# A change to a kernel

A Trainium2 kernel in raw Bass. Each change is traced through the code before it is run; then its result is given, and at the end why.

## The inputs

From the reference program:

~~~python
D_MODEL = 2048
BATCH = 1
SEQ = 256
DEPTH = 2
CHUNK = 64
N_META = 16
N_MIXERS = 2
N_MLA = (DEPTH + N_MIXERS - 1) // N_MIXERS
N_LRU = DEPTH // N_MIXERS
MLA_HEADS = 16
Q_LORA = 512
KV_LORA = 512
QK_NOPE = 128
QK_ROPE = 64
V_HEAD = 128
ROPE_THETA = 10000.0
Q_BLOCK = 128
D_RNN = D_MODEL
RNN_BLOCKS = 16
RNN_BW = D_RNN // RNN_BLOCKS
CONV_W = 4
LRU_C = 8.0
D_FF = -(-8 * D_MODEL // (3 * 256)) * 256
RMS_EPS = 1e-6
NEG_BIG = -1e30
HEAD_DIM = 64
HALF_DIM = HEAD_DIM // 2
N_MIXERS_2 = 4
N_HEADS_PER_MIXER = 8
MIX_WIDTH = N_MIXERS_2 * N_HEADS_PER_MIXER * HEAD_DIM
IN_COLS = 4 * MIX_WIDTH + N_HEADS_PER_MIXER
N_QK_NORMED = 3
DILATED_SEGMENTS = ((128, 1), (512, 4), (2048, 16))
MOBA_BLOCK = 256
MOBA_TOPK = 3
MOBA_Q_CHUNK = 64
NEG = -1e30
SCALE = HEAD_DIM ** -0.5
_drawn_inputs = setup_inputs
def setup_inputs(seed=0):
    out = dict(first_inputs(seed))
    for name, value in second_inputs(seed + 1).items():
        if name != "x":
            out[name + "_2"] = value
    return out
def setup_inputs(seed=0):
    import zlib
    import numpy as np
    out = dict(_drawn_inputs(seed))
    spreads = {}
    factors = {'norm_mix': 4.079,
     'mla_q_norm': 8.0,
     'mla_kv_norm': 8.0,
     'lru_b_gate_a': 8.0,
     'lru_b_gate_x': 8.0,
     'norm_gain_2': 4.891,
     'q_norm_gain_2': 8.0,
     'k_norm_gain_2': 8.0}
    for name, (base, spread) in spreads.items():
        noise = np.random.default_rng([zlib.crc32(name.encode()), seed]).standard_normal(out[name].shape)
        drawn = base * np.exp(spread * noise) if base else spread * noise
        out[name] = __import__('jax').numpy.asarray(drawn.astype(out[name].dtype))
    for name, factor in factors.items():
        out[name] = (out[name] * factor).astype(out[name].dtype)
    return out
~~~

## The kernel

This version passes the check below. Parts that the changes do not touch are left out, as marked.

~~~python
from contextlib import ExitStack
import concourse.bass as bass
import numpy as np
from concourse import mybir
F32 = mybir.dt.float32
F32R = mybir.dt.float32r
ALU = mybir.AluOpType
ACT = mybir.ActivationFunctionType
X = mybir.AxisListType.X
P = 128
D = 2048
KD = D // P
META = 16
SEQ = 256
# ... lines 15 to 24 left out
QK = NOPE + ROPE
VH = 128
# ... lines 27 to 32 left out
HD = 64
MIX = 2048
SCALE2 = HD ** -0.5
# ... lines 36 to 39 left out
UQ = 2 * QK
# ... lines 41 to 60 left out
def constant_tables():
    at, n = table_columns()
    out = np.zeros((P, n), np.float32)
    p = np.arange(P)
    def put(name, value):
        out[:, at[name][0]:at[name][1]] = value
    put("ident", np.eye(P))
    put("ones", 1.0)
    put("pairs", p[:, None] // HD == p[None, :] // HD)
    put("swap", p[:, None] == (p[None, :] // HD) * HD + (p[None, :] % HD + HD // 2) % HD)
    inv = np.float32(1.0) / (np.float32(10000.0) ** (np.arange(0, HD, 2, dtype=np.float32) / np.float32(HD)))
    ang = np.arange(T, dtype=np.float32)[:, None] * inv[None, :].astype(np.float32)
    row = p % HD % (HD // 2)
    sign = np.where(p % HD < HD // 2, -1.0, 1.0)
    put("cos", np.cos(ang).T[row])
    put("sin", np.sin(ang).T[row] * sign[:, None])
    chunk = np.where(np.arange(T) < META, 0, 1 + (np.arange(T) - META) // CHUNK)
    masks = np.zeros((P, MS), np.float32)
    for q0, at_key, keys in QT:
        masks[:, at_key:at_key + keys] = np.where(chunk[None, :keys] <= chunk[np.minimum(q0 + p, T - 1)][:, None], 0.0, NEG)
    put("mla_mask", masks)
    def two_tiles(f):
        return np.concatenate([f(p[:, None], p[None, :]), f(P + p[:, None], np.arange(2 * P)[None, :])], 1)
    def dilated(q, k):
        d = q - k
        count = ((d >= 0) & (d <= 128)) * 1 + ((d >= 0) & (d % 4 == 0)) + ((d >= 0) & (d % 16 == 0))
        return np.where(count > 0, np.log(np.maximum(count, 1)), NEG)
    put("dil_mask", two_tiles(dilated))
    put("causal", two_tiles(lambda q, k: np.where(k <= q, 0.0, NEG)))
    k = p[:, None]
    put("stick", np.concatenate([k < np.arange(2 * P)[None, :], k < p[None, :]], 1))
    put("after", p[:, None] > p[None, :])
# ... lines 93 to 99 stand in the diff
    with ExitStack() as ctx:
        sems = {}
        def sem(name):
            sems[name] = ctx.enter_context(nc.semaphore(name))
            return sems[name]
        def sb(name, shape, dt=F32, stack=ctx):
            return stack.enter_context(nc.sbuf_tensor(name, shape, dt))
# ... lines 107 to 110 left out
        w_hi = sb("w_hi", [P, 2, SLOT], F32R)
        w_lo = sb("w_lo", [P, 2, SLOT], F32R)
        tab = sb("tab", [P, NT])
# ... lines 114 to 118 left out
        xn = sb("xn", [P, 4, T])
        with ExitStack() as s:
# ... lines 121 to 131 left out
            kn = sb("kn", [P, 2, T], F32, s)
# ... lines 133 to 144 left out
        with ExitStack() as s:
# ... lines 146 to 152 left out
            la = sb("la", [P, 4, T], F32, s)
            lb = sb("lb", [P, 4, T], F32, s)
# ... lines 155 to 163 stand in the diff
            t2 = sb("t2", [P, 4, SEQ], F32, s)
            head_hl = sb("head_hl", [P, 2, 4, SEQ], F32R, s)
# ... lines 166 to 171 left out
            lf = sb("lf", [P, 3, 16], F32, s)
            lf_wide = sb("lf_wide", [P, 2, P], F32, s)
            cum_hi = sb("cum_hi", [P, SEQ], F32R, s)
            cum_lo = sb("cum_lo", [P, SEQ], F32R, s)
# ... lines 176 to 179 left out
            r_tok = sb("r_tok", [P, 2, 8], F32, s)
            cq = xn[:, 2, SEQ:SEQ + 16].rearrange("p (a b) -> p a b", a=2)
        ps = ctx.enter_context(nc.psum_tensor("ps", [P, 8, 512], F32))
        def tb(name, rows=slice(0, P)):
            a, b = TC[name]
            return tab[rows, a:b]
        def vc(name, i=0, n=1):
            if isinstance(i, int):
                return vec[:, VC[name] + i:VC[name] + i + n]
            return vec[:, bass.ds(VC[name] + i, n)]
        landed = [sem(f"landed{i}") for i in range(RAW)]
        first_in = sem("first_in")
        hi_half = sem("hi_half")
        lo_half = sem("lo_half")
        slot_half = sem("slot_half")
# ... lines 195 to 199 left out
        slot_done = sem("slot_done")
        pair_free = [sem("pair0_free"), sem("pair1_free")]
        tables_in = sem("tables_in")
# ... lines 203 to 209 stand in the diff
        acc_folded = sem("acc_folded")
        ln_made = sem("ln_made")
# ... lines 212 to 264 left out
        root_made = sem("root_made")
# ... lines 266 to 276 stand in the diff
        wide_cleared = sem("wide_cleared")
        rows_made = sem("rows_made")
        rows_rounded = sem("rows_rounded")
        sel_made = sem("sel_made")
        cq_summed = sem("cq_summed")
        cq_made = sem("cq_made")
# ... lines 283 to 288 left out
        r_tok_made = sem("r_tok_made")
# ... lines 290 to 320 left out
        def after(place, turns, slots=4, blocks=1):
            return Place(place.n + turns * slots, place.p[0] + turns * blocks, place.p[1] + turns * blocks)
# ... lines 323 to 325 left out
        FT = FH // 256
        FFN = [after(WO, 4), None]
# ... lines 328 to 331 left out
        B2 = after(FFN[1], 2 * (FT + 4))
        UNITS = 8
        LT = 2 * UNITS + 4
# ... lines 335 to 365 left out
        def cols(w, k0, kn, col, n=256):
            v = w.rearrange("(k p) n -> p k n", p=P)[:, k0:k0 + kn, :]
            return v[:, :, col:col + n] if isinstance(col, int) else v[:, :, bass.ds(col, n)]
# ... lines 369 to 374 stand in the diff
            if n == HEAD.n - 1:
# ... lines 376 to 385 left out
            nope, rope = slice(0, 2 * NOPE), slice(2 * NOPE, UQ)
            return [(heads[:, :, :, 0:NOPE], joint(hi, nope), joint(lo, nope)),
                    (heads[:, :, :, NOPE:QK], joint(hi, rope), joint(lo, rope))]
        def chunk_at(t, c):
            return t[:, c, :] if isinstance(c, int) else t[:, bass.ds(c, 1), :].rearrange("p o t -> p (o t)")
# ... lines 391 to 398 stand in the diff
            def load(n, rn, src, kn, width, first=False):
                if not first:
                    sp.wait_ge(lo_made, n - RAW + 1 + 4 * rn)
                sp.dma_start(slot_view(raw, n % RAW, kn, width), src).then_inc(landed[n % RAW], 16)
# ... lines 403 to 406 left out
            def tokens_in(i):
                sp.dma_start(h[:, 4 * i:4 * i + 4, :], xv[:, 4 * i:4 * i + 4, :]).then_inc(x_in[i], 16)
            tokens_in(0)
            sp.dma_start(vec[:], vecs).then_inc(vecs_in, 16)
            sp.dma_start(slot_view(raw, 0, 8, 256)[:, 0:4, :], cols(mla_w_in, 0, 4, 0)).then_inc(first_in, 16)
            sp.dma_start(slot_view(raw, 0, 8, 256)[:, 4:8, :], cols(mla_w_in, 4, 4, 0)).then_inc(landed[0], 16)
# ... lines 413 to 418 left out
            sp.dma_start(tab[:], tables).then_inc(tables_in, 16)
# ... lines 420 to 465 left out
            with sp.Fori(0, 4) as r:
# ... lines 467 to 470 left out
                for x in range(2):
                    load(LRU.n + 6 + x, LRT * r,
                         lru_y_gates[:, bass.ds(2 * r + x, 1), :], 1, WG)
            for half in range(2):
                for i in range(4):
                    load(LWO.n + 4 * half + i, 0, cols(lru_w_o, 8 * half, 8, 256 * i), 8, 256)
# ... lines 477 to 487 stand in the diff
                sp.wait_ge(y2_made, before(u, ROTATED) + 1 + PER_LAYER[ROTATED] * layer)
                for a in range(4):
                    sp.dma_start(t2[32 * a:32 * a + 32, :, :],
# ... lines 491 to 499 stand in the diff
                        unit_slots(layer, u, part)
                with sp.Fori(0, 4) as r:
                    for i in range(4):
                        k0 = KD * layer + 8 * (i // 2)
                        load(B2.n + 8 * UNITS + i, r + LT * layer,
# ... lines 505 to 507 left out
            for r in range(4):
                for x in range(2):
                    sp.wait_ge(pair_free[x], end.p[x] - 3 + r)
                    two = slice(4 * r + 2 * x, 4 * r + 2 * x + 2)
                    sp.dma_start(out_k[:, two, :], h[:, two, META:T]).then_inc(out_done, 16)
            sp.wait_ge(out_done, 8 * 16)
        @block.tensor
        def _(pe):
            def use_slot(n, rn, kn, width, k0, a_hi, a_lo, outs, first, last, moving_weights=False, at_chunk=None,
                         more=None, ahead=None):
                hi, lo = slot_view(w_hi, n % 2, kn, width), slot_view(w_lo, n % 2, kn, width)
                half = 4 if kn == 11 else kn // 2
                for k in range(kn):
                    if k == 0:
                        pe.wait_ge(lo_half, n + 1 + 4 * rn)
                    if k == half:
                        mm.then_inc(slot_half, 1)
                        pe.wait_ge(lo_made, n + 1 + 4 * rn)
                    if at_chunk is not None:
                        at_chunk(k0 + k)
                    x_of = (a_hi[:, k0 + k, :], a_lo[:, k0 + k, :])
                    if ahead is not None and k0 + k < 4:
                        x_of = (ahead[:, 0, k, :], ahead[:, 1, k, :])
                    for out, c in outs:
                        for i, (w, x) in enumerate(((hi, x_of[0]), (hi, x_of[1]), (lo, x_of[0]))):
                            l, r = (x[:, c], w[:, k, :]) if moving_weights else (w[:, k, c], x)
                            mm = pe.matmul(out, l, r, start=first and k == 0 and i == 0,
                                           stop=last and k == kn - 1 and i == 2)
                if more:
                    mm = more()
                mm.then_inc(slot_done, 1)
            def bank(b, n=T, rows=slice(0, P)):
                return ps[rows, b, 0:n]
            def pair_wait(x, count):
# ... lines 542 to 555 stand in the diff
            def turns(place, count, kn, a_hi, a_lo, tokens, at_chunk=None, behind=None, add=0):
                turn(place, add, add, kn, a_hi, a_lo, tokens, at_chunk, behind)
                with pe.Fori(1, count) as r:
                    turn(place, r + add, r + add, kn, a_hi, a_lo, tokens)
            def sum_squares(nm, blocks, tokens, b=4, of=acc):
# ... lines 561 to 565 left out
                pe.matmul(bank(b, tokens), ones[:], of[:, 0, 0:tokens], start=blocks > 2, stop=True).then_inc(ss_made, 1)
# ... lines 567 to 582 left out
            def three_passes(out, w, a, at, rows, first, last):
                for k in rows:
                    for i, (wt, x) in enumerate(((w[0], a[0]), (w[0], a[1]), (w[1], a[0]))):
                        mm = pe.matmul(out, wt[:, k, at:at + P], x[:, k, :], start=first and k == rows[0] and i == 0,
# ... lines 587 to 625 left out
            def turn_values(hs, r):
                if not isinstance(r, int) or hs > 0:
                    pe.wait_ge(mpt_out, hs + 2 * r)
                for x in range(2):
                    pe.wait_ge(vt_out, 2 * hs + x + 1 + 4 * r)
                    for tt in range(3):
                        tn = min(P, T - P * tt)
                        mm = pe.transpose(ps[0:tn, 2 + x, VH * tt:VH * tt + VH], vT[:, x, P * tt:P * tt + tn], tb("ident"))
# ... lines 634 to 720 left out
            def lru_turn(r, at_chunk=None):
                turn(LRU, LRT * r, LRT * r, 8, xh, xl, T, at_chunk,
                     {1: lambda: sum_squares(N_MIX1, 8, T)} if at_chunk else None)
                def gates(x):
# ... lines 725 to 727 left out
                    for c in range(2):
                        pe.wait_ge(xc_ready, 2 * x + c + 1 + 4 * r)
                        for g in range(2):
                            at = slice(W8 + P * (2 * c + g), W8 + P * (2 * c + g + 1))
                            hi, lo = w_hi[:, n % 2, at], w_lo[:, n % 2, at]
                            for i, (w, a) in enumerate(((hi, xc_hi), (hi, xc_lo), (lo, xc_hi))):
                                mm = pe.matmul(bank(4 + 2 * c + g), w, a[:, 2 * x + c, :], start=i == 0, stop=i == 2)
# ... lines 735 to 737 left out
                turn(after(LRU, 1), LRT * r, LRT * r, 8, x_hi[:, :, META:T], x_lo[:, :, META:T], SEQ,
                     more={2: lambda: gates(0), 3: lambda: gates(1)})
# ... lines 740 to 761 left out
            xh2, xl2 = x_hi[:, :, 0:SEQ], x_lo[:, :, 0:SEQ]
            for layer in range(2):
                def scores2(u):
                    m, is_normed, _ = unit_kind(u)
                    if is_normed:
                        pe.wait_ge(qk_made, before(u, NORMED) + 1 + PER_LAYER[NORMED] * layer)
# ... lines 768 to 773 stand in the diff
                        rows = slice(64 * (hd % 2), 64 * (hd % 2) + 64)
                        q, k = qk[rows, hd // 2, :], qk[rows, 2 + hd // 2, :]
                        if m == 1:
                            pe.matmul(ps[:, 4 + hd, 0:256], k[:, 0:P], q, start=True, stop=True)
                            mm = pe.matmul(ps[:, 4 + hd, 256:384], k[:, P:256], q[:, P:256], start=True, stop=True)
# ... lines 779 to 782 left out
                        mm = pe.matmul(low, q[:, 0:P], k[:, 0:P], start=True, stop=not forget)
# ... lines 784 to 786 left out
                        mm = pe.matmul(high, q[:, P:256], k, start=True, stop=not forget)
                        if forget:
                            pe.matmul(high, select, cum_hi[rows, :], start=False, stop=False)
                            mm = pe.matmul(high, select, cum_lo[rows, :], start=False, stop=True)
                    mm.then_inc(s_made, 1)
                def turn_probs2(u):
                    if unit_kind(u)[0] == 1:
                        pe.wait_ge(sp_made, before(u, STICK) + 1 + 2 * layer)
                        for hd in range(4):
# ... lines 796 to 798 left out
                            mm = pe.matmul(ps[:, 4 + hd, 256:384], tb("after"), w[:, 256:384], start=True, stop=True)
                        mm.then_inc(after_made, 1)
                    else:
                        pe.wait_ge(p_made, 2 * (before(u, NORMED) + 1 + PER_LAYER[NORMED] * layer))
                        for hd in range(4):
                            for a in (0, 128, 256):
                                mm = pe.transpose(ps[:, 4 + hd, a:a + P], s2[:, hd, a:a + P], tb("ident"))
                        mm.then_inc(pt_made, 1)
                def values2(u):
                    pe.wait_ge(pt_ready, 2 * (u + 1 + UNITS * layer))
                    for hd in range(4):
# ... lines 810 to 813 left out
                        mm = pe.matmul(out[:, P:256], v2[:, 1, vh], p2[:, hd, 256:384], start=False, stop=True)
                    mm.then_inc(o_made, 1)
                def both_parts(table, first_bank):
                    for x in range(2):
                        for part in range(2):
                            mm = pe.matmul(ps[:, first_bank + x, :], table[:],
# ... lines 820 to 822 left out
                def head_squares(u):
                    if unit_kind(u)[1]:
# ... lines 825 to 827 left out
                        mm = both_parts(pairs_r, 5)
                        mm.then_inc(ss2_made, 1)
                rl = LT * layer
# ... lines 831 to 833 left out
                for u in range(UNITS):
# ... lines 835 to 882 stand in the diff
                    if k % 2 == 0:
# ... lines 884 to 887 left out
                def late_half(x, chunks):
                    n = out_place.n + 2 + x
                    hi, lo = slot_view(w_hi, n % 2, 8, 256), slot_view(w_lo, n % 2, 8, 256)
                    for k in chunks:
                        if k in (8, 12):
                            pe.wait_ge((lo_half, lo_made)[k // 12], n + 1 + 4 * rl)
# ... lines 894 to 897 left out
                        for m in range(2):
                            for i, (w, a) in enumerate(((hi, xh2), (hi, xl2), (lo, xh2))):
                                mm = pe.matmul(bank(2 * x + m, SEQ), w[:, k - 8, P * m:P * m + P], a[:, k, :], start=False,
                                               stop=k == KD - 1 and i == 2)
                        if k == 11:
                            mm.then_inc(slot_half, 1)
                    return mm
                for x in range(2):
                    pair_wait(x, out_place.p[x] + rl)
# ... lines 907 to 912 left out
                late_half(0, (14, 15)).then_inc(slot_done, 1)
                late_half(1, (14, 15)).then_inc(slot_done, 1)
                with pe.Fori(1, 4) as r:
                    turn(out_place, r + rl, r + rl, 8, xh2, xl2, SEQ, ahead=head_hl)
        @block.scalar
        def _(act):
            def hi(n, rn, width, wider=False, between=None):
                act.wait_ge(landed[n % RAW], 16 * (n // RAW + 1) + 16 * rn)
                if n >= 2:
                    act.wait_ge(slot_done if wider else slot_half, n - 1 + 4 * rn)
                for r, h_part, _ in pieces(n, width, 0):
                    e = act.activation(h_part, r, ACT.Copy)
                e.then_inc(hi_half, 1)
                if between:
                    between()
                if n >= 2:
                    act.wait_ge(slot_done, n - 1 + 4 * rn)
# ... lines 930 to 941 left out
            def upper(nm, chunks, to, tokens, sym=0, behind=None):
                for c in range(chunks):
                    act.wait_ge(xn_made, nm.x0 + c + 1 + 16 * sym)
                    act.activation(to[:, c, 0:tokens], xn[:, c % 4, 0:tokens], ACT.Copy).then_inc(xhi_made, 1)
                    if behind:
                        behind(c)
            def split_ahead(src, to):
                for b in range(2):
                    act.activation(to[:, 0, 2 * b:2 * b + 2, :], src[:, 2 * b:2 * b + 2, :], ACT.Copy).then_inc(ahead_hi, 1)
# ... lines 951 to 956 left out
            def turn(place, rn, width, read_out, tail, before_last=None, behind_first=None, rounded=False):
                if not rounded:
                    hi(place.n + 2, rn, width)
                    if before_last:
                        before_last()
                    hi(place.n + 3, rn, width)
                if tail:
                    hi(place.n + 4, rn, tail)
                read_out(0)
                if behind_first:
                    behind_first()
                if tail:
                    hi(place.n + 5, rn, tail)
                read_out(1)
# ... lines 971 to 1239 left out
            def gained_squares(blocks):
                for b in blocks:
                    act.wait_ge(acc_made, N_GAINED.a0 + (b if b >= 2 else 0))
                    for i in range(2):
                        c = 2 * b + i
                        e = act.activation(sq[:, b % 2, i, 0:SEQ], h[:, c, META:T], ACT.Square, scale=vc("norm_final", c))
                    e.then_inc(sq_made, 1)
            hi(B2.n + 2, 0, W8)
            gained_squares(range(4))
            hi(B2.n + 3, 0, W8)
# ... lines 1250 to 1258 stand in the diff
                        act.wait_ge(mean_made, 1)
                        act.activation(r_final, ps[:, 4, 0:SEQ], ACT.Ln, bias=EPS, scale=1.0 / D).then_inc(ln_made, 1)
# ... lines 1261 to 1281 left out
                def turned(u):
# ... lines 1283 to 1285 left out
                    else:
                        act.wait_ge(pt_made, before(u, NORMED) + 1 + PER_LAYER[NORMED] * layer)
                        act.activation(p2[:, 0:2, :], ps[:, 4:6, 0:384], ACT.Copy).then_inc(pt_ready, 1)
                for u in range(UNITS):
# ... lines 1290 to 1292 left out
                    def queries_keys(x):
                        act.wait_ge(slot_done, n + x + 3 + 4 * rl)
# ... lines 1295 to 1297 left out
                        if x == 1:
                            act.wait_ge(pair_free[1], B2.p[1] + 2 * u + 1 + rl)
                            act.activation(head_hl[:, 0, :, :], t1[:], ACT.Copy).then_inc(sq2_hi, 1)
                    turn(after(B2, 2 * u), rl, W8, queries_keys if is_normed else nothing, W8,
                         before_last=(lambda: exps2(u - 1)) if u > 0 else None,
                         behind_first=token_factors if u == 0 else None, rounded=u == 0 and layer == 0)
# ... lines 1304 to 1310 stand in the diff
                            act.activation(lf[:, 1, :], lf[:, 1, :], ACT.Ln, bias=1.0).then_inc(f_act, 1)
# ... lines 1312 to 1316 left out
                    def values_gates(x):
                        act.wait_ge(slot_done, n + 4 + x + 3 + 4 * rl)
# ... lines 1319 to 1324 stand in the diff
                            if u == UNITS - 1:
                                act.wait_ge(slot_done, n + 8 + 4 * rl)
                                split(yT, (2, 3), SEQ)
                        else:
                            act.wait_ge(pair_free[1], B2.p[1] + 2 * u + 2 + rl)
# ... lines 1330 to 1358 left out
        def _(dve):
# ... lines 1360 to 1411 left out
            def turn(place, rn, width, read_out, tail):
                lo(place.n + 2, rn, width)
                lo(place.n + 3, rn, width)
                if tail:
                    lo(place.n + 4, rn, tail)
                read_out(0)
                if tail:
                    lo(place.n + 5, rn, tail)
                read_out(1)
# ... lines 1421 to 1768 left out
            for i in range(4):
# ... lines 1770 to 1773 left out
                dve.tensor_tensor(hv, ps[:, 2 * i:2 * i + 2, 0:SEQ], hv, ALU.add).then_inc(pair_free[x], 1)
                if i > 0:
                    dve.wait_ge(sq_made, N_FFN1.sq0 + i)
                    dve.wait_ge(acc_made, N_FFN1.a0 + i)
                    dve.tensor_tensor(acc[:, :, 0:SEQ], acc[:, :, 0:SEQ], sq[:, 1 - x, :, 0:SEQ],
                                      ALU.add).then_inc(acc_made, 1)
# ... lines 1780 to 1784 left out
            def gained_sums(blocks):
                for b in blocks:
                    dve.wait_ge(sq_made, N_GAINED.sq0 + b + 1)
                    dve.wait_ge(acc_made, N_GAINED.a0 + b + 1)
                    dve.tensor_tensor(acc_gained, acc_gained, sq[:, b % 2, :, 0:SEQ], ALU.add).then_inc(acc_made, 1)
# ... lines 1790 to 1794 left out
            dve.tensor_copy(pairs_r[:], tb("pairs")).then_inc(heads_rounded, 1)
            idn = TC["ident"][0]
            for r0 in (0, HD):
                sel = dve.tensor_copy(sel_r[r0:r0 + HD, :], tab[r0:r0 + HD, idn + r0:idn + r0 + 8])
            sel.then_inc(sel_made, 1)
            dve.memset(lf_wide[:], 0.0).then_inc(wide_cleared, 1)
# ... lines 1801 to 1809 stand in the diff
                    r = rstd[:, 0:SEQ]
                    if layer == 0:
                        dve.tensor_scalar(r, ps[:, 4, 0:SEQ], EPS / D, EPS * EPS, ALU.mult, ALU.add).then_inc(mean_made, 1)
                        dve.wait_ge(ss_made, N_GAINED.n0 + 1)
                        dve.wait_ge(mean_made, 1)
                        dve.scalar_tensor_tensor(r, ps[:, 5, 0:SEQ], 1.0 / D, r, ALU.mult, ALU.add).then_inc(mean_made, 1)
                    else:
                        dve.tensor_scalar(r, ps[:, 4, 0:SEQ], 1.0 / D, EPS, ALU.mult, ALU.add).then_inc(mean_made, 1)
# ... lines 1818 to 1825 left out
                def masked_scores(u, before_max=None):
                    dve.wait_ge(s_made, u + 1 + UNITS * layer)
                    if unit_kind(u)[0] == 1:
                        sd = before(u, STICK) + 2 * layer
                        dve.tensor_scalar(s2[:], S4, SCALE2, None, ALU.mult).then_inc(stick_chain, 1)
# ... lines 1831 to 1835 left out
                    dve.scalar_tensor_tensor(s2[:], S4, SCALE2, mask, ALU.mult, ALU.add).then_inc(s_masked, 1)
# ... lines 1837 to 1883 left out
                for u in range(UNITS):
# ... lines 1885 to 1895 left out
                    for i in range(4, 6):
                        if not is_normed:
                            x = i - 4
                            dve.wait_ge(slot_done, n + x + 3 + 4 * rl)
                            dve.tensor_tensor(qk[:, 2 * x:2 * x + 2, :], ps[:, 2 * x:2 * x + 2, 0:SEQ], rms(SEQ),
                                              ALU.mult).then_inc(pair_free[x], 1)
                        lo(n + i, rl, W8)
                        if u == 0 and i == 4:
# ... lines 1904 to 1912 stand in the diff
                                          ALU.subtract).then_inc(sq2_made, 1)
                    lo(n + 6, rl, W8)
# ... lines 1915 to 1933 stand in the diff
                                              lf[:, 1, :].rearrange("p (a b) -> p a b", a=2), ALU.add)
                        dve.tensor_tensor(lf[:, 2, :], lf[:, 2, :], lf[:, 1, :], ALU.add).then_inc(f_ready, 1)
                    if is_normed:
                        dve.wait_ge(ss2_made, nd + 1)
                        dve.scalar_tensor_tensor(t2[:], ps[:, 5:7, :].rearrange("p b (a t) -> p (b a) t", a=2), 1.0 / HD,
                                                 eps_r2.unsqueeze(1).broadcast_to([P, 4, SEQ]),
                                                 ALU.mult, ALU.add).then_inc(ss2_scaled, 1)
                        dve.wait_ge(rstd2_made, 1 + nd)
                        gi = (0, 0, 1, 2)[m] + 3 * layer
                        for x, gain in enumerate(("qg2", "kg2")):
                            y = dve.scalar_tensor_tensor(qk[:, 2 * x:2 * x + 2, :], qk[:, 2 * x:2 * x + 2, :], vc(gain, gi),
                                                         t2[:, 2 * x:2 * x + 2, :], ALU.mult, ALU.mult)
# ... lines 1946 to 1959 stand in the diff
                        dve.wait_ge(y2_made, 1 + rd)
                        dve.tensor_tensor(t1[:], qk[:], cos4, ALU.mult).then_inc(t2_made, 1)
                    lo(n + 7, rl, W8)
                    if rotated:
                        dve.wait_ge(halves_swapped, 64 * (1 + rd))
# ... lines 1965 to 1970 stand in the diff
                        split(yT, (2, 3), SEQ, 6 + 6 * layer)
# ... lines 1972 to 1979 stand in the diff
                masked_scores(UNITS - 1, lambda: lo(out_place.n + 1, rl, W8))
                split(yT, (4, 5, 6), SEQ, 6 + 6 * layer)
                lo(out_place.n + 2, rl, W8)
                probabilities(UNITS - 1)
                lo(out_place.n + 3, rl, W8)
# ... lines 1985 to 1999 left out
def kernel(**inputs):
# ... lines 2001 to 2007 left out
    vecs = np.concatenate([
# ... lines 2009 to 2011 left out
        heads(a["q_norm_gain_2"]), heads(a["k_norm_gain_2"]),
# ... lines 2013 to 2024 stand in the diff
        "lru_w_o": a["lru_w_o"][0], "ffn_w_gu": a["ffn_w_gu"], "ffn_w_down": a["ffn_w_down"],
        "w_in_2": w_in_2, "w_out_2": a["w_out_2"],
    }
    arrays = {k: np.ascontiguousarray(v) for k, v in arrays.items()}
# ... lines 2029 to 2031 left out
    build(nc, outT=outT, **aps)
    r = run_bass_kernel_spmd(nc, [{k + "_dram": v for k, v in arrays.items()}], core_ids=[0])
    return np.ascontiguousarray(r.results[0]["outT_dram"].T).reshape(1, SEQ, D)
~~~

## The check

Each version is built for the chip and then run in the instruction-level simulator with its race detector on. The run must end, and the outputs must be finite and agree with the reference within bounds. A version can fail by a data race, a semaphore race, a deadlock, NaN or inf, wrong values, a read of memory that it has not written, or a refusal by the build. The simulator fills memory that was never written with NaN and refuses most reads of bytes that still belong to an earlier tile.

## Change 1, to the kernel above

~~~diff
--- before.py
+++ after.py
@@ -93,7 +93,7 @@
     put("upto8", 8.0 * (p[:, None] <= p[None, :]))
     put("ones8", 8.0)
     return out
-def build(nc, xT, vecs, tables, wf, mla_w_in, mla_w_uq, mla_w_ukv, mla_w_o, lru_w_in, lru_y_gates,
+def build(nc, xT, vecs, tables, w_vf, mla_w_in, mla_w_uq, mla_w_ukv, mla_w_o, lru_w_in, lru_y_gates,
           lru_w_o, ffn_w_gu, ffn_w_down, w_in_2, w_out_2, outT):
     VC, NV = vector_columns()
     TC, NT = table_columns()
@@ -155,9 +155,6 @@
             lt = sb("lt", [P, 4, T], F32, s)
             lvec = sb("lvec", [P, 6, KD], F32, s)
         with ExitStack() as s:
-            wf_raw = sb("wf_raw", [P, 2, KD * 8], F32, s)
-            wf_hl = sb("wf_hl", [P, KD, 16], F32R, s)
-            fT = xn[0:16, 1, 0:SEQ]
             yT = sb("yT", [P, KD, SEQ], F32, s)
             qk = sb("qk", [P, 4, SEQ], F32, s)
             t1 = sb("t1", [P, 4, SEQ], F32, s)
@@ -203,7 +200,6 @@
         ones_made = sem("ones_made")
         vecs_in = sem("vecs_in")
         x_in = [sem(f"x_in{i}") for i in range(4)]
-        wf_in = sem("wf_in")
         sq_made = sem("sq_made")
         acc_made = sem("acc_made")
         ss_made = sem("ss_made")
@@ -266,11 +262,7 @@
         scan_step = sem("scan_step")
         lru_out = sem("lru_out")
         y_read = sem("y_read")
-        wfhi_made = sem("wfhi_made")
-        wf_ready = sem("wf_ready")
-        f_made = sem("f_made")
-        fT_made = sem("fT_made")
-        f_turned = sem("f_turned")
+        f_out = sem("f_out")
         f_chain = sem("f_chain")
         f_act = sem("f_act")
         f_ready = sem("f_ready")
@@ -369,6 +361,8 @@
         def slot_view(t, i, kn, n):
             return t[:, i, 0:kn * n].rearrange("p (k n) -> p k n", k=kn)
         def pieces(n, width, half):
+            if n in VF_SLOTS:
+                width = WVF
             a = first_part(width)
             w = slice(0, a) if half == 0 else slice(a, width)
             r, hi, lo = raw[:, n % RAW, w], w_hi[:, n % 2, w], w_lo[:, n % 2, w]
@@ -391,8 +385,11 @@
         W8 = 8 * 256
         W11 = 11 * 256
         WG = W8 + 4 * P
+        VF = 256 + 8
+        WVF = 8 * VF
+        VF_SLOTS = (B2.n + 4, B2.n + 6)
         def first_part(width):
-            return {W8: 4 * 256, W11: 4 * 256, WG: 4 * 256, 4 * UQ: 2 * UQ}[width]
+            return {W8: 4 * 256, W11: 4 * 256, WG: 4 * 256, WVF: 4 * VF, 4 * UQ: 2 * UQ}[width]
         block = ctx.enter_context(nc.Block())
         @block.sync
         def _(sp):
@@ -477,11 +474,15 @@
             square(LWO, lru_w_o, 2)
             ffn(1)
             w2 = w_in_2.rearrange("l d n -> (l d) n").rearrange("(k p) n -> p k n", p=P)
+            wvf2 = w_vf.rearrange("l d n -> (l d) n").rearrange("(k p) n -> p k n", p=P)
             wo2 = w_out_2.rearrange("l d n -> (l d) n").rearrange("(k p) n -> p k n", p=P)
             def unit_slots(layer, u, part):
                 for i in range(4):
                     c0, k0 = MIX * (2 * part + i % 2) + 256 * u, KD * layer + 8 * (i // 2)
-                    load(B2.n + 4 * part + i, 2 * u + LT * layer, w2[:, k0:k0 + 8, c0:c0 + 256], 8, 256)
+                    if u == 0 and part == 1 and i % 2 == 0:
+                        load(B2.n + 4 + i, LT * layer, wvf2[:, k0:k0 + 8, :], 8, VF)
+                    else:
+                        load(B2.n + 4 * part + i, 2 * u + LT * layer, w2[:, k0:k0 + 8, c0:c0 + 256], 8, 256)
                     if u > 0 and part == 0 and i == 2 and unit_kind(u - 1)[2]:
                         swap_halves(layer, u - 1)
             def swap_halves(layer, u):
@@ -491,9 +492,6 @@
                                  qk[32 * (a ^ 1):32 * (a ^ 1) + 32, :, :]).then_inc(halves_swapped, 16)
             for layer in range(2):
                 unit_slots(layer, 0, 0)
-                if layer == 0:
-                    sp.wait_ge(slot_done, B2.n)
-                    sp.dma_start(wf_raw[:].rearrange("p a b -> p (a b)"), wf).then_inc(wf_in, 16)
                 unit_slots(layer, 0, 1)
                 for u in range(1, UNITS):
                     for part in range(2):
@@ -542,14 +540,14 @@
                 if not isinstance(count, int) or count > 0:
                     pe.wait_ge(pair_free[x], count)
             def turn(place, rn, rp, kn, a_hi, a_lo, tokens, at_chunk=None, behind=None, values=False,
-                     more=None, ahead=None):
+                     more=None, ahead=None, value_cols=256):
                 for i in range(4):
                     x, last = i % 2, i >= 2
                     if not last:
                         pair_wait(x, place.p[x] + rp)
                     moving = values and x == 0
-                    use_slot(place.n + i, rn, kn, 256, kn * last, a_hi, a_lo,
-                             [(bank(2 * x + m, 256 if moving else tokens), slice(P * m, P * m + P)) for m in range(2)],
+                    use_slot(place.n + i, rn, kn, value_cols if moving else 256, kn * last, a_hi, a_lo,
+                             [(bank(2 * x + m, value_cols if moving else tokens), slice(P * m, P * m + P)) for m in range(2)],
                              not last, last, moving, at_chunk if x == 0 else None, (more or {}).get(i), ahead)
                     if behind and i in behind:
                         behind[i]()
@@ -768,6 +766,8 @@
                     if m == 3:
                         pe.wait_ge(sel_made, 1)
                         pe.wait_ge(rows_made, 1 + layer)
+                    if u == 1:
+                        pe.wait_ge(rows_made, 1 + layer)
                     if u > 0:
                         pe.wait_ge(y_made, u + UNITS * layer)
                     for hd in range(4):
@@ -835,48 +835,34 @@
                     place = after(B2, 2 * u)
                     turn(place, rl, rl, 8, xh2, xl2, SEQ, normed(N_LAYER[layer]) if u == 0 else None,
                          layer_sums if u == 0 else None)
-                    if u == 0:
-                        pe.wait_ge(wf_ready, 1 + layer)
-                        pe.matmul(ps[0:16, 7, 0:SEQ], wf_hl[:, 0, :], xh2[:, 0, :], start=True, stop=False)
-                        pe.matmul(ps[0:8, 7, 0:SEQ], wf_hl[:, 0, 0:8], xl2[:, 0, :], start=False, stop=False)
-                        for k in range(1, KD):
-                            pe.matmul(ps[0:8, 7, 0:SEQ], wf_hl[:, k, 0:8], xl2[:, k, :], start=False, stop=False)
-                            mm = pe.matmul(ps[0:16, 7, 0:SEQ], wf_hl[:, k, :], xh2[:, k, :], start=False, stop=k == KD - 1)
-                        mm.then_inc(f_made, 1)
-                    else:
+                    if u > 0:
                         turn_probs2(u - 1)
-                    def turn_forget():
-                        pe.wait_ge(fT_made, 1 + layer)
+                    def turn_factors():
                         pe.wait_ge(rstd_made, R_MADE[layer])
-                        for tt in range(2):
-                            for part in range(2):
-                                mm = pe.matmul(ps[:, 4, 8 * tt:8 * tt + 8], fT[:, P * tt:P * tt + P],
-                                               tab[0:16, TC["ident"][0] + 8 * part:TC["ident"][0] + 8 * part + 8],
-                                               start=part == 0, stop=part == 1)
-                        mm.then_inc(f_turned, 1)
                         for tt in range(2):
                             mm = pe.matmul(ps[:, 4, 32 + 8 * tt:40 + 8 * tt], rstd[:, P * tt:P * tt + P],
                                            tab[:, TC["ident"][0]:TC["ident"][0] + 8], start=True, stop=True)
                         mm.then_inc(r_turned, 1)
                     def sum_forget():
                         pe.wait_ge(f_ready, 1 + layer)
-                        pe.matmul(ps[:, 4, 16:24], tb("upto8"), lf[:, 2, 0:8], start=True, stop=True)
-                        pe.matmul(ps[:, 4, 24:32], tb("ones8"), lf[:, 2, 0:8], start=True, stop=False)
-                        pe.matmul(ps[:, 4, 24:32], tb("upto8"), lf[:, 2, 8:16], start=False, stop=True)
-                        pe.matmul(ps[:, 4, 256:384], lf_wide[:, 0, :], tb("upto8"), start=True, stop=True)
-                        pe.matmul(ps[:, 4, 384:512], lf_wide[:, 0, :], tb("ones8"), start=True, stop=False)
-                        pe.matmul(ps[:, 4, 384:512], lf_wide[:, 1, :], tb("upto8"), start=False,
+                        pe.matmul(ps[:, 7, 16:24], tb("upto8"), lf[:, 2, 0:8], start=True, stop=True)
+                        pe.matmul(ps[:, 7, 24:32], tb("ones8"), lf[:, 2, 0:8], start=True, stop=False)
+                        pe.matmul(ps[:, 7, 24:32], tb("upto8"), lf[:, 2, 8:16], start=False, stop=True)
+                        pe.matmul(ps[:, 7, 256:384], lf_wide[:, 0, :], tb("upto8"), start=True, stop=True)
+                        pe.matmul(ps[:, 7, 384:512], lf_wide[:, 0, :], tb("ones8"), start=True, stop=False)
+                        pe.matmul(ps[:, 7, 384:512], lf_wide[:, 1, :], tb("upto8"), start=False,
                                   stop=True).then_inc(cq_summed, 1)
                     def behind_first(u=u):
                         if u > 0:
                             values2(u - 1)
                         else:
-                            turn_forget()
+                            turn_factors()
                         head_squares(u)
                     behind = {0: behind_first}
-                    if u == 0:
+                    if u == 1:
                         behind[1] = sum_forget
-                    turn(after(place, 1), rl, rl, 8, xh2, xl2, SEQ, behind=behind, values=True)
+                    turn(after(place, 1), rl, rl, 8, xh2, xl2, SEQ, behind=behind, values=True,
+                         value_cols=VF if u == 0 else 256)
                     scores2(u)
                 out_place = after(B2, 2 * UNITS)
                 def result_split(k):
@@ -1250,9 +1236,6 @@
             gained_squares(range(4, 8))
             for layer in range(2):
                 rl = LT * layer
-                if layer == 0:
-                    act.wait_ge(wf_in, 16)
-                act.activation(wf_hl[:, :, 0:8], chunk_at(wf_raw, layer).rearrange("p (a b) -> p a b", b=8), ACT.Copy).then_inc(wfhi_made, 1)
                 def token_factors():
                     if layer == 0:
                         act.wait_ge(ss_made, N_GAINED.n0 + 1)
@@ -1304,7 +1287,7 @@
                     if u > 0:
                         turned(u - 1)
                     def head_rsqrt():
-                        if u == 0:
+                        if u == 1:
                             act.wait_ge(f_chain, 3 + 3 * layer)
                             act.activation(lf[:, 1, :], lf[:, 1, :], ACT.Exp, scale=-1.0).then_inc(f_act, 1)
                             act.wait_ge(f_act, 1 + 2 * layer)
@@ -1319,6 +1302,8 @@
                         if x == 0:
                             if u == 0:
                                 act.wait_ge(r_tok_made, 1 + layer)
+                                act.activation(lf[:, 0, :].rearrange("p (a b) -> p a b", a=2), ps[:, 0:2, 256:VF],
+                                               ACT.Copy).then_inc(f_out, 1)
                             for tt in range(2):
                                 c = act.activation(v2[:, tt, :], ps[:, tt, 0:256], ACT.Copy, scale=r_tok[:, tt, 0:1])
                             c.then_inc(pair_free[0], 1)
@@ -1801,9 +1786,6 @@
             dve.wait_ge(wide_cleared, 1)
             for layer in range(2):
                 rl = LT * layer
-                dve.wait_ge(wfhi_made, 1 + layer)
-                dve.tensor_tensor(wf_hl[:, :, 8:16], chunk_at(wf_raw, layer).rearrange("p (a b) -> p a b", b=8),
-                                  wf_hl[:, :, 0:8].bitcast(F32), ALU.subtract).then_inc(wf_ready, 1)
                 def token_means():
                     nm = N_LAYER[layer]
                     dve.wait_ge(ss_made, nm.n0 + 1)
@@ -1904,9 +1886,6 @@
                             token_means()
                     if u > 0:
                         turned(u - 1)
-                    else:
-                        dve.wait_ge(f_made, 1 + layer)
-                        dve.tensor_copy(fT, ps[0:16, 7, 0:SEQ]).then_inc(fT_made, 1)
                     if is_normed:
                         dve.wait_ge(sq2_hi, 1 + nd)
                         dve.tensor_tensor(head_hl[:, 1, :, :], t1[:], head_hl[:, 0, :, :].bitcast(F32),
@@ -1915,19 +1894,9 @@
                     if u > 0:
                         gated_result(u - 1)
                     else:
-                        dve.wait_ge(f_turned, 1 + layer)
                         dve.wait_ge(r_turned, 1 + layer)
                         dve.tensor_copy(r_tok[:].rearrange("p a b -> p (a b)"), ps[:, 4, 32:48]).then_inc(r_tok_made, 1)
-                        dve.wait_ge(r_tok_made, 1 + layer)
-                        for tt in range(2):
-                            f = dve.scalar_tensor_tensor(lf[:, 0, 8 * tt:8 * tt + 8], ps[:, 4, 8 * tt:8 * tt + 8],
-                                                         r_tok[:, tt, 0:1], vc("fb2", 8 * layer, 8), ALU.mult, ALU.add)
-                        f.then_inc(f_chain, 1)
-                        dve.wait_ge(f_chain, 1 + 3 * layer)
-                        dve.scalar_tensor_tensor(lf[:, 1, :], lf[:, 0, :], -1.0, lf[:, 0, :],
-                                                 ALU.mult, ALU.max).then_inc(f_chain, 1)
-                        dve.tensor_scalar(lf[:, 2, :], lf[:, 0, :], -1.0, 0.0, ALU.mult, ALU.max).then_inc(f_chain, 1)
-                        dve.wait_ge(f_chain, 3 + 3 * layer)
+                    if u == 1:
                         dve.wait_ge(f_act, 2 + 2 * layer)
                         for c in (0, HD):
                             dve.tensor_tensor(lf_wide[:, :, c:c + 8], lf[:, 2, :].rearrange("p (a b) -> p a b", a=2),
@@ -1946,14 +1915,6 @@
                         y.then_inc(y2_made if rotated else qk_made, 1)
                     if u == UNITS - 1:
                         split_ahead(yT, head_hl, 2 * layer)
-                    if u == 0:
-                        dve.wait_ge(cq_summed, 1 + layer)
-                        dve.tensor_scalar(xn[:, 2, SEQ:SEQ + 16], ps[:, 4, 16:32], -SCALE2, None,
-                                          ALU.mult).then_inc(cq_made, 1)
-                        dve.tensor_copy(cum_hi[:], ps[:, 4, 256:512]).then_inc(rows_rounded, 1)
-                        dve.wait_ge(rows_rounded, 1 + layer)
-                        dve.tensor_tensor(cum_lo[:], ps[:, 4, 256:512], cum_hi[:].bitcast(F32),
-                                          ALU.subtract).then_inc(rows_made, 1)
                     if rotated:
                         cos4 = tb("cos")[:, 0:SEQ].unsqueeze(1).broadcast_to([P, 4, SEQ])
                         sin4 = tb("sin")[:, 0:SEQ].unsqueeze(1).broadcast_to([P, 4, SEQ])
@@ -1965,6 +1926,14 @@
                         dve.tensor_tensor(t2[:], t2[:], sin4, ALU.mult).then_inc(t2_made, 1)
                         dve.wait_ge(t2_made, 2 + 2 * rd)
                         dve.tensor_tensor(qk[:], t1[:], t2[:], ALU.add).then_inc(qk_made, 1)
+                    if u == 1:
+                        dve.wait_ge(cq_summed, 1 + layer)
+                        dve.tensor_scalar(xn[:, 2, SEQ:SEQ + 16], ps[:, 7, 16:32], -SCALE2, None,
+                                          ALU.mult).then_inc(cq_made, 1)
+                        dve.tensor_copy(cum_hi[:], ps[:, 7, 256:512]).then_inc(rows_rounded, 1)
+                        dve.wait_ge(rows_rounded, 1 + layer)
+                        dve.tensor_tensor(cum_lo[:], ps[:, 7, 256:512], cum_hi[:].bitcast(F32),
+                                          ALU.subtract).then_inc(rows_made, 1)
                     lo(n + 8, rl, W8)
                     dve.wait_ge(slot_done, n + 4 + 1 + 3 + 4 * rl)
                     if u == UNITS - 1:
@@ -1972,8 +1941,19 @@
                     if u == 0:
                         dve.wait_ge(rstd_made, R_MADE[layer])
                     dve.tensor_tensor(g2[:], ps[:, 2:4, 0:SEQ], rms(SEQ), ALU.mult).then_inc(pair_free[1], 1)
+                    if u == 0:
+                        dve.wait_ge(f_out, 1 + layer)
+                        for tt in range(2):
+                            f = dve.scalar_tensor_tensor(lf[:, 0, 8 * tt:8 * tt + 8], lf[:, 0, 8 * tt:8 * tt + 8],
+                                                         r_tok[:, tt, 0:1], vc("fb2", 8 * layer, 8), ALU.mult, ALU.add)
+                        f.then_inc(f_chain, 1)
                     if u < UNITS - 1:
                         lo(n + 9, rl, W8)
+                    if u == 0:
+                        dve.wait_ge(f_chain, 1 + 3 * layer)
+                        dve.scalar_tensor_tensor(lf[:, 1, :], lf[:, 0, :], -1.0, lf[:, 0, :],
+                                                 ALU.mult, ALU.max).then_inc(f_chain, 1)
+                        dve.tensor_scalar(lf[:, 2, :], lf[:, 0, :], -1.0, 0.0, ALU.mult, ALU.max).then_inc(f_chain, 1)
                     if layer == 0 and u in (1, 2, 3, 4):
                         final_h(range(4 * u - 4, 4 * u))
                 out_place = after(B2, 2 * UNITS)
@@ -2013,12 +1993,12 @@
         np.broadcast_to(a["forget_bias_2"].reshape(1, 16), (P, 16))], axis=1)
     assert vecs.shape[1] == vector_columns()[1]
     w_in_2 = a["w_in_2"]
-    wf = w_in_2[:, :, 4 * MIX:].reshape(2 * KD, P, 8).transpose(1, 0, 2).reshape(P, -1)
+    w_vf = np.concatenate([w_in_2[:, :, 2 * MIX:2 * MIX + 256], w_in_2[:, :, 4 * MIX:]], axis=2)
     y = a["lru_w_in"][0][D // 2:, D:].reshape(KD // 2, P, 8, 256).transpose(1, 2, 0, 3).reshape(P, 8, -1)
     gates = np.stack([a["lru_w_gate_a"][0], a["lru_w_gate_x"][0]], axis=1).transpose(2, 0, 1, 3).reshape(P, 8, -1)
     arrays = {
         "xT": np.concatenate([a["meta_tokens"], a["x"][0]], axis=0).T,
-        "vecs": vecs, "tables": constant_tables(), "wf": wf,
+        "vecs": vecs, "tables": constant_tables(), "w_vf": w_vf,
         "mla_w_in": a["mla_w_in"][0], "mla_w_uq": a["mla_w_uq"][0], "mla_w_ukv": a["mla_w_ukv"][0],
         "mla_w_o": a["mla_w_o"][0], "lru_w_in": a["lru_w_in"][0],
         "lru_y_gates": np.concatenate([y, gates], axis=2),
~~~

### Trace

1. The hunks in order.
 - `build` takes `w_vf` for `wf`.
 - `wf_raw`, `wf_hl`, `fT` go, so later buffers of that scope start 2 KiB lower.
 - Semaphores `wf_in`, `wfhi_made`, `wf_ready`, `f_made`, `fT_made`, `f_turned` go; `f_out` comes.
 - `pieces` switches width to `WVF` for slots `B2.n + 4` and `B2.n + 6`; `first_part` gains `WVF`.
 - SP loads these two slots from `wvf2`, 264 columns; the `wf` DMA goes.
 - PE `turn` gains `value_cols`; `scores2` waits `rows_made` at u == 1; the bank 7 forget matmuls go; `turn_forget` becomes `turn_factors`; `sum_forget` moves from bank 4, u = 0 to bank 7, u = 1.
 - ACT: the exp/ln chain moves to u == 1; a copy of `ps[:, 0:2, 256:VF]` into `lf[:, 0, :]` is added.
 - DVE: the `fT` copy goes; the bias chain moves to the end of u = 0; `lf_wide`, `cq`, `cum_hi`, `cum_lo` move to u = 1.
 - The host builds `w_vf`.

2. Shapes. `w_vf` joins columns 4096..4351 and the last 8, giving (2, 2048, 264). The old load at u = 0, part 1, i even had `c0 = MIX * 2`, the same 256 columns. Here `k0` is 16·layer + 0 or 8, as before. A slot takes 8·264 = 2112 elements; the 11-chunk slots already need 2816 of `SLOT`, so it fits.

3. Do all parties agree on the slot width? ACT and DVE go through `pieces(n, width, half)` with n = `B2.n + 8u + ...`, so u = 1 gives 12 and 14 and never matches; layer 1 carries `rl` separately and matches at u = 0. SP uses `B2.n + 4 + i` with i = 0, 2. PE has `moving = values and x == 0`, i = 0 and 2, with `VF if u == 0`. Half boundary: `4 * VF` = 1056 elements is chunk 4, and `half = kn // 2` = 4. The four views coincide. `VF_SLOTS` is assigned after `B2` and before the engine bodies call `pieces`.

4. PSUM output of the value turn: `bank(m, 264)` for banks 0 and 1, 1056 bytes each, within the 2 KiB bank that the Trainium skill's PSUM page sets as the limit of one matmul. One group per bank, `start` at the first product only, so no second group clears its bits. Values sit in 0:256 and the forget logits in 256:264, token-major, with the same three hi/lo products.

5. Is the new ACT copy ordered? `act.wait_ge(slot_done, n + 4 + x + 3 + 4 * rl)` with x = 0 is n + 7, so slot n + 6 (the last one into banks 0 and 1) has finished. The copy precedes the `v2` copies on ACT, whose last one raises `pair_free[0]`; the same page calls ScalarE's queue strict FIFO, so PE cannot overwrite 256:264 before that read. Input [128, 2, 8] matches the rearranged 16 columns; PSUM to SBUF fp32 is legal on ACT.

6. DVE's end of u = 0. It waits `f_out` 1 + layer, then multiplies by `r_tok` and adds `fb2`. The old `dve.wait_ge(r_tok_made, 1 + layer)` is gone: does DVE read its own `r_tok` unfinished? ACT waits `r_tok_made` before the copy that raises `f_out`, so the wait carries it. `f_chain` goes 0→1, then `wait 1`, then 2 and 3; layer 1 goes 3→4, wait 4, 5, 6. Those match ACT's 3 + 3·layer.

7. Can `f_out` block forever? DVE has done `lo(n + 8)` before it. ACT, in the value turn, does its tail `hi(n + 8)` and then `read_out(0)`; that needs PE up to n + 6, already implied by DVE's wait for n + 8 slots. `lo(n + 9)` comes after, and ACT's `hi(n + 9)` follows `read_out(0)` without needing the bias chain. No cycle.

8. u = 1 chain. ACT waits `f_chain` 3, raises `f_act` to 2; DVE waits it and forms `lf_wide` and `lf[:, 2, :]`, raising `f_ready`. The dropped DVE wait `f_chain, 3 + 3 * layer` guarded DVE's own `lf[:, 2, :]`; ACT waited for that value before `f_act`, so it is covered transitively. PE's `sum_forget`, behind slot i = 1, waits `f_ready`. DVE reaches it after `lo(n + 6)`, which needs only slot n + 4 finished, i = 0 of the same PE turn, and after `gated_result(0)`, whose `values2(0)` runs in `behind[0]`. All come earlier on PE. Where `head_rsqrt` is called is left out; `c0` puts units 0 and 1 in one mixer's 512 columns, so its old place at u = 0 should exist at u = 1.

9. Is bank 7 free then? Probabilities of unit 0 were transposed into banks 4 to 7; `values2(0)` first waits `pt_ready` 2, so both readers finished. `head_squares` uses 5 and 6. The output bank of `values2` is left out, but DVE's `gated_result(0)` stands before `f_ready` in DVE order, so a bank 7 output would be due for reading beforehand too. The groups within bank 7 (16:24, 24:32, 256:384, 384:512) open one after another, disjoint in columns, none interleaved.

10. Then `scores2(1)` writes bank 7 at hd = 3. DVE still reads `ps[:, 7, 256:512]` until `rows_made`. The added `if u == 1: pe.wait_ge(rows_made, 1 + layer)` closes it. Could that wait cycle? DVE raises `rows_made` after `lo(n + 7)` and `qk_made`, before `lo(n + 8)`, needing `cq_summed` (raised behind i = 1) and, if unit 1 is rotated, `halves_swapped`. The swap is SP's after its i = 2 load of unit 2, which needs no later DVE result than an ordinary rotated unit did. It terminates.

11. u = 0 bank 4: `turn_factors` keeps `rstd_made`, which follows the mean reads of banks 4 and 5. The `r_tok` copy reads 32:48 before DVE's `qk_made` for unit 0, which `scores2(0)` waits on, so the loss of the old cumulative reads there opens nothing.

12. Layer reuse. Layer 1's `lf[:, 0, :]` write follows `r_tok_made` 2, later than layer 0's DVE reads. `cum_hi` and `cq` are rewritten at layer 1 u = 1, after layer 0's unit 7 is finished. `lf[:, 2, :]` is rewritten after DVE waited `cq_summed`.

13. Address shift: buffers slide 2 KiB lower over memory of the MLA and LRU scopes. Their phases end before the second FFN, and the first writes shown (`pairs_r`, `sel_r`, `lf_wide`) follow its results on DVE. The exact overlay is left out. No printed use of a removed name remains.

14. Weighing: no fault found on the printed lines. The riskiest access is `scores2(1)` over bank 7, closed by the new `rows_made` wait; next is DVE's `r_tok` read, closed through `f_out`. The forecast is a pass.

Verdict before the run: it passes the check (chance of passing: 84 in 100).

### Result

The version failed with a data race.

~~~text
RaceCondition: Single-core race (core 0)
WRITE(w_hi) without proper synchronization with prior op READ(w_hi) which is PE instruction #17364, but this WRITE is only synchronized with PE instructions through #17362.
Prior Instruction I-8377 :  PE Matmult out=[dt.float32@ps_set:[[4096, 128], [1, 256]]] in=[dt.float32r@x_lo_set+3264:[[4352, 128], [1, 256]], dt.float32r@w_hi_set+3840:[[5632, 128], [1, 128]]] start_tensor_calc=False stop_tensor_calc=False tile_size=(128, 128) tile_position=(0, 0) 
Current Instruction I-18106 : ACT Activation wait:S[slot_half]>=332 out=[dt.float32r@w_hi_set+2816:[[5632, 128], [1, 1056]]] in=[dt.float32@raw_set+2816:[[11264, 128], [1, 1056]], 0, 1, 0] func=ActivationFunctionType.Copy  update:S[hi_half]++1
~~~

## Trying a fix

ACT's write covers `w_hi` 2816 to 3871: slot index 1, the 1056-element first half of `WVF`. The wait `slot_half` >= 332 gives slot number 333. PE #17364 reads `w_hi` at 3840, element 1024 of that buffer, with `x_lo` at 3264 = 12·272: chunk 12, so k = 4 of slot `B2.n + 2`. `slot_half` is raised after k = 3, #17362. The old slot's half ends at 1024, but the change's `4 * VF` reaches 1056, so ACT overwrites 32 elements of chunk 4 in use. The first half needs `slot_done` of the slot two before. `hi` has that choice as `wider`; putting the test there covers `B2.n + 4` and `B2.n + 6`, both layers. The same overlap exists in `w_lo`; `lo` likely follows `hi_half`, hence the new wait. Later W8 halves are narrower and safe.

~~~diff
--- before.py
+++ after.py
@@ -906,5 +906,5 @@
                 act.wait_ge(landed[n % RAW], 16 * (n // RAW + 1) + 16 * rn)
                 if n >= 2:
-                    act.wait_ge(slot_done if wider else slot_half, n - 1 + 4 * rn)
+                    act.wait_ge(slot_done if wider or n in VF_SLOTS else slot_half, n - 1 + 4 * rn)
                 for r, h_part, _ in pieces(n, width, 0):
                     e = act.activation(h_part, r, ACT.Copy)
~~~

For both wide slots, ACT now starts its first half after PE has finished the whole slot two before. `hi` already waited for that same `slot_done` count before its second half, and PE needs nothing of the new slot to reach it, so a deadlock is unlikely. No count or buffer size changes. The remaining risks are the left-out `lo`, which must order its write behind `hi_half`, and a second fault in the moved forget chain or the shifted buffers. Chance of passing: 83 in 100.

The patched version passed the check.

The run confirms that the later wait at `B2.n + 4` cures the race; a chip run was not made. That `w_lo` is protected through `hi_half` rests on the left-out `lo`. "covers `B2.n + 4` and `B2.n + 6`" orders too much: the second replaces `B2.n + 4`, of equal width, and gives up its first half's overlap with that slot's later chunks for nothing. Passing `wider` at `hi(place.n + 4, rn, tail)` for that one turn is another place.

## Why change 1 failed

A signal raised at the half of a slot frees only the elements before that slot's own half boundary. The rule comes from `first_part` and `use_slot`. Before the change both halves were equally wide at this place, so the same wait sufficed. A chip can be harmed: the Trainium skill's architecture page says engines run in parallel and unsynchronised access to the same memory is a real hazard, so ACT may overwrite weights before PE reads them (not run).

The trace in hindsight. Step 3 is where it went wrong. It compared SP, ACT, DVE and PE for the two wide slots and found that "The four views coincide". That holds within each slot, but the reuse of `w_hi[:, n % 2]` was never traced: the half boundary of slot n was not set against that of slot n − 2.

The printed line `act.wait_ge(slot_done if wider else slot_half, n - 1 + 4 * rn)` gives the hint. Its `wider` flag already let a first half wait for the whole older slot, yet the printed turns pass `hi(place.n + 4, rn, tail)` without it.

Step 14 therefore ranked the bank 7 write as the riskiest access and left the weight buffer out.

To carry over. When a change widens the chunks of one slot in a double buffer that is released by halves, compare the new first half in elements with the part that the previous occupant's half signal frees, at the change into the wide width as well as out of it.
